# A change to a kernel

A Trainium2 kernel in Tile. Each change is traced through the code before it is run; then its result is given, and at the end why.

## The inputs

From the reference program:

~~~python
D_MODEL = 1024
BATCH = 1
SEQ = 512
DEPTH = 1
HEAD_DIM = 64
ROPE_THETA = 500000.0
ROT_DIM = HEAD_DIM // 4
Q_BLOCK = 128
NEG_INF = -1e30
DIFF_HEADS = 4
DIFF_QK_DIM = HEAD_DIM
DIFF_V_DIM = 2 * HEAD_DIM
MLA_HEADS = 8
MLA_Q_RANK = 384
MLA_KV_RANK = 256
MLA_NOPE_DIM = 64
MLA_ROPE_DIM = 32
MLA_V_DIM = 64
DIL_PATTERNS = ((128, 1), (512, 4), (2048, 16))
DIL_GROUPS = len(DIL_PATTERNS)
DIL_HEADS = 4
DIL_QK_DIM = HEAD_DIM
DIL_V_DIM = 2 * HEAD_DIM
BRANCH_A = DIFF_HEADS * DIFF_V_DIM
BRANCH_B = MLA_HEADS * MLA_V_DIM
BRANCH_C = DIL_HEADS * DIL_V_DIM
N_BRANCHES = 3
IN_SIZES = (DIFF_HEADS * 2 * DIFF_QK_DIM, DIFF_HEADS * 2 * DIFF_QK_DIM, DIFF_HEADS * DIFF_V_DIM,
            MLA_Q_RANK, MLA_KV_RANK, MLA_ROPE_DIM,
            DIL_GROUPS * DIL_HEADS * DIL_QK_DIM, DIL_GROUPS * DIL_HEADS * DIL_QK_DIM,
            DIL_GROUPS * DIL_HEADS * DIL_V_DIM,
            N_BRANCHES * D_MODEL)
IN_WIDTH = int(sum(IN_SIZES))
N_EXPERTS = 16
TOP_K = 2
~~~

The reference program's inputs, by name, type and shape:

~~~text
x: float32 [1, 512, 1024]
positions: int32 [1, 512]
ln_in_g: float32 [1024]
ln_in_b: float32 [1024]
w_in: float32 [1, 1024, 8352]
b_gate: float32 [1, 3072]
lam_q1: float32 [1, 64]
lam_k1: float32 [1, 64]
lam_q2: float32 [1, 64]
lam_k2: float32 [1, 64]
diff_norm_g: float32 [1, 128]
mla_q_norm_g: float32 [1, 384]
mla_kv_norm_g: float32 [1, 256]
w_mla_qb: float32 [1, 384, 768]
w_mla_kvb: float32 [1, 256, 1024]
w_branch_a: float32 [1, 512, 1024]
w_branch_b: float32 [1, 512, 1024]
w_branch_c: float32 [1, 512, 1024]
w_out: float32 [1, 1024, 1024]
ln1_g: float32 [1, 1024]
ln1_b: float32 [1, 1024]
router_w: float32 [1024, 16]
router_bias: float32 [16]
w_exp_gate: float32 [1, 16, 1024, 256]
w_exp_up: float32 [1, 16, 1024, 256]
w_exp_down: float32 [1, 16, 256, 1024]
w_sh_gate: float32 [1, 1024, 256]
w_sh_up: float32 [1, 1024, 256]
w_sh_down: float32 [1, 256, 1024]
ln2_g: float32 [1, 1024]
ln2_b: float32 [1, 1024]
~~~

## The kernel

This version passes the check below. Parts that the changes do not touch are left out, as marked.

~~~python
import math
from contextlib import ExitStack
import concourse.bass as bass
import concourse.tile as tile
from concourse import mybir
from concourse._compat import with_exitstack
import concourse._compat as _compat
def _warn_once_fixed(msg, *args, **kwargs):
    pass
_compat.warn_once_per_call_stack = _warn_once_fixed
_compat.log.warn_once_per_call_stack = _warn_once_fixed
try:
    import concourse.bass as _b
    _b.log.warn_once_per_call_stack = _warn_once_fixed
except Exception:
    pass
F32 = mybir.dt.float32
FR = mybir.dt.float32r
BF = mybir.dt.bfloat16
I32 = mybir.dt.int32
AF = mybir.ActivationFunctionType
OP = mybir.AluOpType
AX = mybir.AxisListType
PSUM = bass.MemoryType.PSUM
DRAM = bass.MemoryType.DRAM
D = 1024
S = 512
NT = 4
KB = 8
NE = 16
NL = 2
CAP = 128
ALPHA = 2.0 ** 0.25
LAM_INIT = 0.8 - 0.6 * math.exp(-0.0)
WCH = 2048
NEG = -1e30
THETA = 500000.0
PLAN = "P0 P1 S0 A0 P2 S2 A1 P3 P4 S3 A2 P5 S5 A3 L0 L1 L2 N T Q0 H0 H1 Q1 H2 H3 Q2 H4 H5 Q3 H6 H7 P6 P7 S6 P8 S7 P9 C0 P10 S9 P11 S10 P12 C1 P13 S12 P14 S13 P15 C2 P16 S15 P17 S16 C3"
ORDER = ("u0 m u1 P20 P21 P30 a0 A0 P22 g0 P31 a1 A1 P23 g1 P32 T0 a2 A2 P33 b g2 a3 T1 A3 R0 M0 g3 R1 c T2 s0 N0 R2 f0 s1 T3 M1 R3 r N1 M2 f1 "
         "h0 N2 k o0 M3 i0 f2 h1 o1 N3 i1 S10 X f3 h2 S11 h3")
AFTER = {0: "o2 i2", 2: "D0", 4: "D1", 6: "D2", 8: "D3"}
class Recorder:
    def __init__(self, engine, ops):
        self.engine, self.ops = engine, ops
    def __getattr__(self, name):
        return lambda *a, **k: self.ops.append(lambda: getattr(self.engine, name)(*a, **k))
class Body:
    def __init__(self, ctx, tc, a, stop=None, dbg=None, cap=CAP):
        self.ctx, self.tc, self.nc, self.a = ctx, tc, tc.nc, a
        self.stop, self.dbg, self.cap = stop, dbg or {}, cap
        self.alt = 0
    def dump(self, name, ap):
        if name in self.dbg:
            self.nc.sync.dma_start(self.dbg[name], ap)
    def recip_sqrt(self, pool, v, eps, n):
        steps = self.recip_sqrt_steps(pool, v, eps, n)
        while True:
            try:
                next(steps)
            except StopIteration as r:
                return r.value
    def recip_sqrt_steps(self, pool, v, eps, n):
        nc = self.nc
        ve = pool.tile([128, n], F32, name="rs_v", bufs=4)
        y = pool.tile([128, n], F32, name="rs_y", bufs=4)
        t = pool.tile([128, n], F32, name="rs_t", bufs=4)
# ... lines 67 to 77 left out
        return y
    def mm3(self, out, lh, ll, rh, rl, start, stop):
        nc = self.nc
        nc.tensor.matmul(out, lh, rh, start=start, stop=False)
        nc.tensor.matmul(out, lh, rl, start=False, stop=False)
        nc.tensor.matmul(out, ll, rh, start=False, stop=stop)
    def slot_tile(self, kind):
        n = self.wn[kind]
        self.wn[kind] = (n + 1) % sum(b[kind] for _, *b in self.wps)
        for pool, *b in self.wps:
            if n < b[kind]:
                return pool.tile([128, self.wlen], FR if kind in (1, 2) else F32, name=f"w{kind}", bufs=b[kind])
            n -= b[kind]
    def wpools(self, wlen, *pools):
        self.wlen, self.wps, self.wn = wlen, list(pools), [0, 0, 0, 0]
    def wstart(self, src, n, kind=0):
        raw = self.slot_tile(kind)
        self.nc.sync.dma_start(raw[:, :n], src)
        return raw
    def wsplit(self, raw, n, steps=1, eng=None):
        hi, lo = self.slot_tile(1), self.slot_tile(2)
        for i in range(0, n, n // steps):
            cs = slice(i, i + n // steps)
            self.split(hi[:, cs], lo[:, cs], raw[:, cs], eng)
        return hi, lo
    def wload(self, src, n):
        return self.wsplit(self.wstart(src, n), n)
    def split(self, hi, lo, src, eng=None):
        nc = self.nc
        nc.scalar.activation(hi, src, AF.Copy)
        (eng or nc.vector).tensor_sub(lo, src, hi.bitcast(F32))
    def evac(self, out, src):
        self.alt ^= 1
        if self.alt:
            self.nc.scalar.activation(out, src, AF.Copy)
        else:
            self.nc.vector.tensor_copy(out, src)
    def mm_bank(self):
        return self.ps.tile([128, 512], F32, name="mm", bufs=2)
    def tr_bank(self):
        return self.ps.tile([128, 512], F32, name="tr", bufs=2)
    def sc_bank(self):
        return self.ps.tile([128, 512], F32, name="sc", bufs=2)
    def pv_bank(self):
        return self.ps.tile([128, 512], F32, name="pv", bufs=1)
    def consts(self):
        nc, tc, ctx = self.nc, self.tc, self.ctx
        cp = self.cp = ctx.enter_context(tc.tile_pool(name="consts", bufs=1))
        self.wctx = ExitStack()
        self.wp = self.wctx.enter_context(tc.tile_pool(name="w", bufs=2))
        self.wpools(1024, (self.wp, 2, 3, 3, 0))
        self.ps = ctx.enter_context(tc.tile_pool(name="psum", bufs=1, space=PSUM))
        self.dp = ctx.enter_context(tc.tile_pool(name="dram", bufs=1, space=DRAM))
        self.pos = cp.tile([128, NT], I32, name="pos")
        nc.gpsimd.dma_start(self.pos, self.a["positions"])
        self.inv = cp.tile([128, 24], F32, name="inv")
        nc.gpsimd.dma_start(self.inv, self.a["inv_freq"].to_broadcast([128, 24]))
        self.jp = cp.tile([128, 128], I32, name="jp")
        nc.gpsimd.iota(self.jp, pattern=[[1, 128]], base=0, channel_multiplier=-1)
        self.idf = cp.tile([128, 128], F32, name="idf")
        nc.vector.tensor_scalar(self.idf, self.jp, 0.0, None, op0=OP.is_equal)
        self.idr = cp.tile([128, 128], FR, name="idr")
        nc.vector.tensor_scalar(self.idr, self.jp, 0.0, None, op0=OP.is_equal)
    def rope_tables(self):
        nc, cp = self.nc, self.cp
        W = 24
        posf = cp.tile([128, NT], F32, name="posf")
# ... lines 145 to 147 left out
        for n in ("ang", "k", "kh", "kl", "t", "u", "cos", "sin"):
            f[n] = (cp if n in ("cos", "sin") else self.t0).tile([128, NT, W], F32, name="rp_" + n)
        v = nc.vector
        sh = [128, NT, W]
        v.tensor_tensor(f["ang"], posf[:, :, None].to_broadcast(sh), inv[:, None, :].to_broadcast(sh), op=OP.mult)
        def rnd(out, src, scale):
            v.tensor_scalar(out, src, scale, None, op0=OP.mult)
            v.tensor_scalar(out, out, 12582912.0, None, op0=OP.add)
            v.tensor_scalar(out, out, -12582912.0, None, op0=OP.add)
# ... lines 157 to 172 left out
        PI = 3.1415925
# ... lines 174 to 180 left out
    def masks(self):
        nc, cp = self.nc, self.cp
        dm = self.jp
        mk = cp.tile([128, 9, 128], BF, name="mk")
        ta = self.t0.tile([128, 128], F32, name="mk_a")
        tb = self.t0.tile([128, 128], F32, name="mk_b")
        def band(out, lo, hi):
            nc.vector.tensor_scalar(ta, dm, float(lo), None, op0=OP.is_lt)
            nc.vector.tensor_scalar(tb, dm, float(hi), None, op0=OP.is_gt)
            nc.vector.tensor_add(ta, ta, tb)
            nc.vector.tensor_scalar(out, ta, NEG, None, op0=OP.mult)
# ... lines 192 to 199 left out
        ki = self.t0.tile([128, 128], I32, name="mk_i")
# ... lines 201 to 203 left out
    def vectors(self):
        nc, cp, a = self.nc, self.cp, self.a
        def cols(name, n):
            t = cp.tile([128, n], F32, name="v_" + name)
            nc.gpsimd.dma_start(t, a[name])
            return t
# ... lines 210 to 215 left out
        lam = self.t0.tile([128, 4, 64], F32, name="lam")
        nc.gpsimd.dma_start(lam, a["lam"].to_broadcast([128, 256]))
        pr = self.t0.tile([128, 2, 64], F32, name="lam_p")
        nc.vector.tensor_mul(pr, lam[:, 0:4:2, :], lam[:, 1:4:2, :])
        sm = cp.tile([128, 2], F32, name="lam_s")
        nc.vector.reduce_sum(sm, pr, axis=AX.X)
        nc.scalar.activation(sm, sm, AF.Exp)
        self.nlam = cp.tile([128, 1], F32, name="nlam")
        nc.vector.tensor_sub(self.nlam, sm[:, 1:2], sm[:, 0:1])
        nc.vector.tensor_scalar(self.nlam, self.nlam, -LAM_INIT, None, op0=OP.add)
        self.ones = cp.tile([128, 128], F32, name="ones")
        nc.vector.memset(self.ones, 1.0 / 128)
        self.eps6 = cp.tile([128, 1], F32, name="eps6")
        nc.vector.memset(self.eps6, 1e-6)
    def ln_norm(self, pool, x, gb):
        nc = self.nc
        st = pool.tile([128, 2, 6], F32, name="ln_st", bufs=2)
        for i in range(2):
            nc.vector.bn_stats(st[:, i, :], x[:, i * 512:(i + 1) * 512])
        mv = pool.tile([128, 2], F32, name="ln_mv", bufs=2)
        nc.vector.bn_aggr(mv, st)
        rs = self.recip_sqrt(pool, mv[:, 1:2], 1e-5, 1)
        nm = pool.tile([128, 1], F32, name="ln_nm", bufs=2)
        nc.vector.scalar_tensor_tensor(nm, mv[:, 0:1], -1.0, rs, op0=OP.mult, op1=OP.mult)
        nc.scalar.activation(x, x, AF.Identity, scale=rs, bias=nm)
        nc.vector.tensor_mul(x, x, gb[:, 0])
        nc.gpsimd.tensor_add(x, x, gb[:, 1])
    def to_T(self, x, c, hi, lo):
        nc = self.nc
        for g in range(2):
            p = self.tr_bank()
            for k in range(4):
                kb = 4 * g + k
                nc.tensor.transpose(p[:, k * 128:(k + 1) * 128], x[:, kb * 128:(kb + 1) * 128], self.idf)
            sl = slice(c * 128, (c + 1) * 128)
            pv = p.rearrange("p (a b) -> p a b", a=4)
            self.split(hi[:, 4 * g:4 * g + 4, sl], lo[:, 4 * g:4 * g + 4, sl], pv)
    def ln_in(self):
        nc, tc, a = self.nc, self.tc, self.a
        self.xctx = ExitStack()
        xp = self.xctx.enter_context(tc.tile_pool(name="xnT", bufs=1, side="right", reuse_waits="tile"))
        self.xh = xp.tile([128, KB, S], FR, name="xh")
        self.xl = xp.tile([128, KB, S], FR, name="xl")
        self.octx = ExitStack()
        self.op = self.octx.enter_context(tc.tile_pool(name="outs", bufs=1, side="right", reuse_waits="tile"))
        self.xn_dram = self.dp.tile([NT, 128, D], F32, name="xn_dram")
        with tc.tile_pool(name="ln0", bufs=1) as lp:
            xs = []
            xin = a["x"].rearrange("(i c) d -> c i d", c=NT)
            for c in range(NT):
                xt = lp.tile([128, D], F32, name="x_in", bufs=NT)
                nc.sync.dma_start(xt, xin[c])
                xs.append(xt)
            gb = lp.tile([128, 2, D], F32, name="gb")
            nc.sync.dma_start(gb, a["ln_in"].to_broadcast([128, 2 * D]))
            for c in range(NT):
                x = xs[c]
# ... lines 273 to 275 left out
    def proj(self, src, ncols, use):
        n = 4 * ncols
        W = [[t[:, :n].rearrange("p (k n) -> p k n", k=4) for t in self.wload(src[:, i * n:(i + 1) * n], n)]
             for i in range(2)]
        for c2 in range(2):
            p = self.mm_bank().rearrange("p (c n) -> p c n", c=2)
            for l in range(2):
                c = 2 * c2 + l
                for kb in range(KB):
                    sl = slice(c * 128, (c + 1) * 128)
                    self.mm3(p[:, l, :ncols], self.xh[:, kb, sl], self.xl[:, kb, sl], W[kb // 4][0][:, kb % 4, :],
                             W[kb // 4][1][:, kb % 4, :], kb == 0, kb == KB - 1)
            use(c2, p[:, :, :ncols])
    def rope(self, q, nh, off, half, coff):
        g = self.nc.gpsimd
        sh = [128, NT, nh, half]
        cs = self.cos[:, :, None, coff:coff + half].to_broadcast(sh)
        sn = self.sin[:, :, None, coff:coff + half].to_broadcast(sh)
        x1 = q[:, :, :, off:off + half]
        x2 = q[:, :, :, off + half:off + 2 * half]
        t = [self.qp.tile([128, 128], F32, name=f"rt{i}", bufs=1)[:, :NT * nh * half]
             .rearrange("p (c h d) -> p c h d", c=NT, h=nh) for i in range(4)]
        g.tensor_tensor(t[0], x1, cs, op=OP.mult)
        g.tensor_tensor(t[1], x2, sn, op=OP.mult)
        g.tensor_tensor(t[2], x2, cs, op=OP.mult)
        g.tensor_tensor(t[3], x1, sn, op=OP.mult)
        g.tensor_tensor(x1, t[0], t[1], op=OP.subtract)
        g.tensor_tensor(x2, t[2], t[3], op=OP.add)
    def qf(self):
        return self.qp.tile([128, NT, 256], F32, name="qf", bufs=3)
    def T(self):
        return self.ap.tile([128, S], FR, name="T", bufs=16)
    def V(self):
        return self.ap.tile([128, 2, NT, 128], FR, name="V", bufs=4)
    def E(self):
        return self.ap.tile([128, 768], F32, name="e", bufs=4)
    def small(self, n, name):
        return self.ap.tile([128, n], F32, name=name, bufs=6)
    def stack_T(self, u, kind):
        nc = self.nc
        hl = self.ap.tile([128, NT, 3, 64], FR, name="hl", bufs=2)
# ... lines 317 to 334 left out
        def use(c2, p):
            if n_u:
                self.evac(qf[:, 2 * c2:2 * c2 + 2, :w], p[:, :, :w])
            for i, V in enumerate(v_tiles):
                sl = slice(w + 128 * i, w + 128 * (i + 1))
                self.split(V[:, 0, 2 * c2:2 * c2 + 2, :], V[:, 1, 2 * c2:2 * c2 + 2, :], p[:, :, sl])
# ... lines 341 to 345 left out
    def stacks(self, qf, kinds):
        return [self.stack_T(qf[:, :, u, :], k) for u, k in enumerate(kinds)]
    def softmax_exp(self, src, out, nmax, scale, rsum):
        nc = self.nc
        sm = self.small(1, "sm")
        nc.scalar.activation(out, src, AF.Exp, bias=nmax, scale=scale, accum_out=sm)
        nc.vector.reciprocal(rsum, sm)
    def pt_tiles(self):
        return (self.ap.tile([128, 1536], FR, name="pth", bufs=2), self.ap.tile([128, 1536], FR, name="ptl", bufs=2))
    def p_T(self, e, l, pth, ptl):
        nc = self.nc
        p = self.tr_bank()
        for kb in range(NT):
            nc.tensor.transpose(p[:, kb * 128:(kb + 1) * 128], e[:, kb * 128:(kb + 1) * 128], self.idf)
        hv = pth[:, :1024].rearrange("p (k n) -> p k n", k=NT)[:, :, l * 128:(l + 1) * 128]
        lv = ptl[:, :1024].rearrange("p (k n) -> p k n", k=NT)[:, :, l * 128:(l + 1) * 128]
        self.split(hv, lv, p.rearrange("p (k n) -> p k n", k=NT))
# ... lines 363 to 389 left out
    def kinds(self, n):
        return ("qqqk", "kk", "")[n % 3] if n >= 6 else "" if n % 3 == 1 else "qqkk"
# ... lines 392 to 394 left out
        for half in range(2):
# ... lines 396 to 428 left out
        nc.scalar.activation(sq, ms, AF.Ln, bias=self.eps6)
        nc.scalar.activation(sq, sq, AF.Exp, scale=-0.5)
        nc.vector.scalar_tensor_tensor(o, o, self.dng, sq, op0=OP.mult, op1=OP.mult)
        nc.gpsimd.dma_start(self.out_dram[h], o)
    def latent_proj(self, i):
        if i == 0:
            t = self.cq = self.qf()
        elif i == 1:
            t = self.cq2 = self.qf()[:, :, :128]
            self.kr = self.ap.tile([128, NT, 32], F32, name="kr", bufs=1)
        else:
            t = self.ckv = self.qf()
        def use(c2, p):
            cs = slice(2 * c2, 2 * c2 + 2)
            self.evac(t[:, cs], p[:, :, :t.shape[2]])
            if i == 1:
                self.evac(self.kr[:, cs], p[:, :, 128:160])
# ... lines 446 to 448 left out
    def latent_norm(self):
        nc = self.nc
        ss = self.ap.tile([128, 3, NT], F32, name="b_ss", bufs=1)
# ... lines 452 to 457 left out
        rs = self.recip_sqrt(self.ap, ss[:, 0:2].rearrange("p a b -> p (a b)"), 1e-6, 2 * NT)
# ... lines 459 to 474 left out
    def b_proj(self, pr):
# ... lines 476 to 482 left out
        V = self.V()
# ... lines 484 to 503 left out
        scale = 96 ** -0.5
# ... lines 505 to 514 left out
        for half in range(2):
# ... lines 516 to 540 left out
    def attn_c(self, h, q, k, Vs):
        nc = self.nc
        pv = self.pv_bank()
        for half in range(2):
# ... lines 545 to 587 left out
        if h == 3:
            t = self.ap.tile([128, 1536], FR, name="pth", bufs=2)
# ... lines 590 to 595 left out
    def attention(self):
        tc = self.tc
        self.out_dram = self.dp.tile([12, 128, S], F32, name="out_dram")
        self.g_dram = self.dp.tile([3, 8, 2, 128, S], F32, name="g_dram")
        with tc.tile_pool(name="attn", bufs=1, reuse_waits="tile") as self.ap, \
                tc.tile_pool(name="qf", bufs=1, reuse_waits="tile") as self.qp:
# ... lines 602 to 610 left out
    def side_weights(self, src):
        raw = self.wp.tile([128, 1024], F32, name="graw", bufs=1)
        self.nc.sync.dma_start(raw, src)
        hi, lo = [self.wp.tile([128, 1024], FR, name=n, bufs=1) for n in ("ghi", "glo")]
        self.split(hi, lo, raw)
        return hi, lo
    def gm_bank(self):
        return self.ps.tile([128, 512], F32, name="gm", bufs=1)
    def gate(self, e, j):
        nc = self.nc
        n = 8 * e + j
        hi, lo = [t.rearrange("p (k n) -> p k n", k=KB) for t in self.side_weights(self.a["w_gate"][n])]
        p = self.gm_bank()
        for kb in range(KB):
            self.mm3(p, hi[:, kb], lo[:, kb], self.xh[:, kb], self.xl[:, kb], kb == 0, kb == KB - 1)
        t = self.ap.tile([128, S], F32, name="gt", bufs=2)
        nc.scalar.activation(t, p, AF.Tanh, scale=0.5, bias=self.hbg[:, n:n + 1])
        return t
    def store_gates(self, e):
        for j in range(8):
            self.nc.gpsimd.dma_start(self.g_dram[e, j, 0], self.gate(e, j))
    def branch_out(self, e, k):
        raw = self.ap.tile([128, S], F32, name="gt", bufs=2)
        self.nc.sync.dma_start(raw, self.out_dram[4 * e + k])
        hi, lo = [self.op.tile([128, S], FR, name=n, bufs=4) for n in ("och", "ocl")]
        self.split(hi, lo, raw)
        return hi, lo
    def branch_mm(self, p, j, w, outs, ks):
        cs = slice(j % 2 * 128, (j % 2 + 1) * 128)
        w = [t[:, :1024].rearrange("p (k n) -> p k n", k=4) for t in w]
        for k in ks:
            self.mm3(p, w[0][:, k, cs], w[1][:, k, cs], *outs[k], k == 0, k == 3)
    def gated(self, p, t, u=None):
        self.nc.vector.scalar_tensor_tensor(t, t, 1.0, p, op0=OP.add, op1=OP.mult)
        if u is not None:
            self.nc.gpsimd.tensor_add(t, t, u)
    def store_branch(self, e):
        nc = self.nc
        outs = [self.branch_out(e, k) for k in range(4)]
        for j in range(8):
            if j % 2 == 0:
                w = self.side_weights(self.a["w_br"][e, j // 2])
            t = self.ap.tile([128, S], F32, name="gt", bufs=2)
            nc.sync.dma_start(t, self.g_dram[e, j, 0])
            u = None
            if e:
                u = self.ap.tile([128, S], F32, name="gt", bufs=2)
# ... lines 658 to 662 left out
    def last_branch(self):
# ... lines 664 to 668 left out
        def begin(j):
# ... lines 670 to 675 left out
            else:
                g[j] = [self.ap.tile([128, S], F32, name="gt", bufs=2) for _ in range(2)]
# ... lines 678 to 693 left out
    def mix(self):
        nc, tc, a = self.nc, self.tc, self.a
        def pool(name, ctx=self.ctx, **kw):
            return ctx.enter_context(tc.tile_pool(name=name, bufs=1, reuse_waits="tile", **kw))
        self.lnp = pool("ln")
        self.xp = pool("xT")
        xp = pool("x1")
        self.x1 = [xp.tile([128, D], F32, name=f"x1{c}") for c in range(NT)]
        self.wp = pool("w2")
        self.wpools(WCH, (self.wp, 3, 4, 4, 1))
        self.yp = pool("ys")
# ... lines 705 to 707 left out
        self.gb1 = pool("gb1", gctx).tile([128, 2, D], F32, name="gb1")
# ... lines 709 to 714 left out
        W = {}
        self.st = [self.lnp.tile([128, 4, 6], F32, name=f"st{c}") for c in range(NT)]
        def wout(q):
            W[q] = [t.rearrange("p (k n) -> p k n", k=KB) for t in self.wsplit(raw[q], WCH, 1 if q else 4)]
        def part(q, c):
            p = self.mm_bank()
            sl = slice(c * 128, (c + 1) * 128)
            for kb in range(KB):
                self.mm3(p[:, :256], self.xh[:, kb, sl], self.xl[:, kb, sl], W[q][0][:, kb], W[q][1][:, kb], kb == 0,
                         kb == KB - 1)
            xs = self.x1[c][:, q * 256:(q + 1) * 256]
            nc.vector.scalar_tensor_tensor(xs, xs, ALPHA, p[:, :256], op0=OP.mult, op1=OP.add)
            nc.vector.bn_stats(self.st[c][:, q], xs)
# ... lines 728 to 736 left out
        self.rest = lambda: self.region(part, gctx, pool)
    def region(self, part, gctx, pool):
        nc, a = self.nc, self.a
        shw, xT, ps, hs, hT, oh, ix = [], {}, {}, {}, {}, {}, {}
# ... lines 741 to 788 left out
                def use(half, y):
                    xs = x[:, half * 512:(half + 1) * 512]
                    nc.vector.scalar_tensor_tensor(xs, xs, ALPHA, y, op0=OP.mult, op1=OP.add)
# ... lines 792 to 814 left out
    def run(self, order):
        for s in order.split():
            self.token(s[0], int(s[1:] or 0))
    def token(self, t, n):
        self.region_step(t, n)
    def estart(self, e, ks):
        self.eraw.setdefault(e, {}).update({k: self.wstart(self.a["w_exp"][e, k], WCH, k // 2 * 3) for k in ks})
    def esplit(self, e, k, eng=None):
        self.eW.setdefault(e, {})[k] = self.wsplit(self.eraw[e][k], WCH, eng=eng)
    def moe_loads(self):
        nc, a, rp = self.nc, self.a, self.lnp
        self.rw = rp.tile([128, KB, 16], F32, name="rw")
        nc.gpsimd.dma_start(self.rw, a["router_w"])
        self.rb = rp.tile([128, NE], F32, name="rb")
        nc.gpsimd.dma_start(self.rb, a["router_bias"].to_broadcast([128, NE]))
    def moe_consts(self):
        nc, rw, rp = self.nc, self.rw, self.lnp
        self.rhl = rp.tile([128, KB, 32], FR, name="rhl")
        nc.vector.tensor_copy(self.rhl[:, :, 0:16], rw)
        nc.vector.tensor_sub(self.rhl[:, :, 16:32], rw, self.rhl[:, :, 0:16].bitcast(F32))
        self.lg = rp.tile([128, NT, NE], F32, name="lg")
        it = self.xp.tile([128, 256], F32, name="h", bufs=2)[:, :128].bitcast(I32)
        nc.gpsimd.iota(it, pattern=[[1, 128]], base=1, channel_multiplier=0)
        self.itf = rp.tile([128, 128], F32, name="itf")
        nc.gpsimd.tensor_copy(self.itf, it)
        self.Lm = rp.tile([128, 128], BF, name="Lm")
        nc.vector.tensor_scalar(self.Lm, self.jp, 0.0, None, op0=OP.is_gt)
        self.on = rp.tile([128, 128], BF, name="on")
        nc.vector.memset(self.on, 1.0)
        self.pw = rp.tile([128, NE], F32, name="pw")
        nc.vector.tensor_scalar(self.pw, self.itf[:, :NE], -1.0, NE + 1.0, op0=OP.mult, op1=OP.add)
        self.eb = rp.tile([128, NE], F32, name="eb")
        nc.vector.tensor_scalar(self.eb, self.itf[:, :NE], float(CAP), -float(CAP), op0=OP.mult, op1=OP.add)
        self.tk = rp.tile([128, NT, 2], BF, name="tk")
        pi = rp.tile([128, 1], I32, name="pi")
# ... lines 850 to 853 left out
        self.x1_dram = self.dp.tile([S, D], F32, name="x1_dram")
        self.ys_dram = self.dp.tile([(NE - NL) * CAP, D], F32, name="ys_dram")
    def ln1_norm(self, c):
        nc, x = self.nc, self.x1[c]
        mv = self.lnp.tile([128, 2], F32, name="ln_mv", bufs=2)
        nc.vector.bn_aggr(mv, self.st[c])
        rs = self.recip_sqrt(self.lnp, mv[:, 1:2], 1e-5, 1)
        nm = self.lnp.tile([128, 1], F32, name="ln_nm", bufs=2)
        nc.vector.scalar_tensor_tensor(nm, mv[:, 0:1], -1.0, rs, op0=OP.mult, op1=OP.mult)
        self.rs1[c] = rs, nm
    def ln1_apply(self, c):
        nc, x = self.nc, self.x1[c]
        rs, nm = self.rs1[c]
        for i in range(2):
            cs = slice(i * 512, (i + 1) * 512)
            nc.scalar.activation(x[:, cs], x[:, cs], AF.Identity, scale=rs, bias=nm)
    def ln1_scale(self, c):
        nc, x, gb = self.nc, self.x1[c], self.gb1
        for i in range(2):
            cs = slice(i * 512, (i + 1) * 512)
            nc.vector.tensor_mul(x[:, cs], x[:, cs], gb[:, 0, cs])
            (nc.vector if c == NT - 1 else nc.gpsimd).tensor_add(x[:, cs], x[:, cs], gb[:, 1, cs])
    def ln1_logits(self, c, xh, xl):
        nc = self.nc
        p = self.pv_bank()
        for kb in range(KB):
            nc.tensor.matmul(p[:, :32], xh[:, kb], self.rhl[:, kb], start=(kb == 0), stop=False)
            nc.tensor.matmul(p[:, :16], xl[:, kb], self.rhl[:, kb, 0:16], start=False, stop=(kb == KB - 1))
        t = self.lnp.tile([128, NE], F32, name="lgt", bufs=2)
        nc.vector.tensor_copy(t, p[:, 16:32])
        nc.vector.tensor_add(self.lg[:, c], p[:, 0:16], t)
    def route(self, tiles):
        nc, v = self.nc, self.nc.vector
        n = len(tiles)
        ts = slice(tiles[0], tiles[0] + n)
        new = self.lnp.tile
        def R(*sh):
            self.cnt = getattr(self, "cnt", 0) + 1
            return new([128, *sh], F32, name=f"r{self.cnt}")
        if tiles[0] == 0:
            for k in ("rs", "o1", "o2", "sel"):
                setattr(self, k, new([128, NT, NE], BF if k == "sel" else F32, name="r_" + k))
        s, o1, o2 = [t[:, ts] for t in (self.rs, self.o1, self.o2)]
        b = R(n, NE)
        nc.scalar.activation(s, self.lg[:, ts], AF.Exp, scale=-1.0)
        v.tensor_scalar(s, s, 1.0, None, op0=OP.add)
        v.reciprocal(s, s)
        v.tensor_add(b, s, self.rb[:, None, :].to_broadcast([128, n, NE]))
        g = b.rearrange("p c (g k) -> p (c g) k", k=4)
        P = R(4 * n, 6)
# ... lines 904 to 907 left out
        v.reduce_max(gs.rearrange("p c g -> p (c g)"), P, axis=AX.X)
        def first_max(o, src, m, op=OP.is_equal, scale=None):
            sh = list(src.shape)
            w = self.pw[:, None, :sh[2]].to_broadcast(sh)
            mx = R(n)
            if n == 1:
                v.reduce_max(mx, src, axis=AX.X)
                v.scalar_tensor_tensor(o[:, 0], src[:, 0], mx, self.pw[:, :sh[2]], op0=OP.is_equal, op1=OP.mult)
                v.reduce_max(mx, o, axis=AX.X)
                v.tensor_scalar(o[:, 0], o[:, 0], mx, scale, op0=op, op1=OP.mult if scale else OP.bypass)
                return
            v.reduce_max(mx, src, axis=AX.X)
            v.tensor_tensor(o, src, mx[:, :, None].to_broadcast(sh), op=OP.is_equal)
            v.tensor_tensor(o, o, w, op=OP.mult)
            v.reduce_max(mx, o, axis=AX.X)
            v.tensor_tensor(o, o, mx[:, :, None].to_broadcast(sh), op=op)
            if scale:
                v.tensor_scalar(o, o, scale, None, op0=OP.mult)
        first_max(pen, gs, None, OP.not_equal, -1e30)
        v.tensor_tensor(g, g, pen.rearrange("p c g -> p (c g)")[:, :, None].to_broadcast([128, 4 * n, 4]), op=OP.add)
        first_max(o1, b, None)
        v.scalar_tensor_tensor(b, o1, -3e30, b, op0=OP.mult, op1=OP.add)
        first_max(o2, b, None)
        v.tensor_add(self.sel[:, ts], o1, o2)
    def route_ranks(self):
        nc, v, sel = self.nc, self.nc.vector, self.sel
        p = self.pv_bank()
        for c in range(NT):
            o = p[:, c * NE:(c + 1) * NE]
            for k in range(c):
                nc.tensor.matmul(o, self.on, sel[:, k], start=(k == 0), stop=False)
            nc.tensor.matmul(o, self.Lm, sel[:, c], start=(c == 0), stop=True)
        for k in range(NT):
            nc.tensor.matmul(p[:, 64:64 + NE], self.on, sel[:, k], start=(k == 0), stop=(k == NT - 1))
        self.rkm = self.lnp.tile([128, NT, NE], F32, name="r_rkm")
        v.scalar_tensor_tensor(self.rkm.rearrange("p a b -> p (a b)"), p[:, :64], 1.0,
                               sel.rearrange("p a b -> p (a b)"), op0=OP.add, op1=OP.mult)
        self.rk = self.lnp.tile([128, 5, NE], F32, name="r_rk")
        nc.scalar.activation(self.rk.rearrange("p a b -> p (a b)"), p[:, :80], AF.Copy)
    def route_late(self):
        self.late = []
        v, g = [Recorder(e, self.late) for e in (self.nc.vector, self.nc.gpsimd)]
        rk, s, o1, o2 = self.rk[:, :NT], self.rs, self.o1, self.o2
        def R(*sh, dt=F32):
            self.cnt += 1
            return self.lnp.tile([128, *sh], dt, name=f"r{self.cnt}")
# ... lines 954 to 956 left out
        v.tensor_copy(far, ok)
        v.memset(far[:, :, NE - NL:], 0.0)
        v.tensor_add(se, rk, self.eb[:, None, :].to_broadcast([128, NT, NE]))
        v.tensor_mul(se, se, far)
        w = [R(NT), R(NT)]
        self.slot = []
# ... lines 963 to 973 left out
        self.w = []
        self.wlast = R(NL, NT)
        for k, o in enumerate((o1, o2)):
            v.tensor_mul(w[k], w[k], tot)
            l = self.wlast if k == 0 else R(NL, NT)
            lt = l.rearrange("p e c -> p c e")
            v.tensor_mul(lt, o[:, :, NE - NL:], ok[:, :, NE - NL:])
            v.tensor_tensor(lt, lt, w[k][:, :, None].to_broadcast([128, NT, NL]), op=OP.mult)
            if k:
                v.tensor_add(self.wlast, self.wlast, l)
            v.tensor_mul(u, o, far)
            f = R(NT)
# ... lines 986 to 991 left out
        for k, o in enumerate((o1, o2)):
            v.tensor_mul(u, o, ok)
            v.tensor_tensor(u, u, w[k][:, :, None].to_broadcast([128, NT, NE]), op=OP.mult)
            if k == 0:
                v.tensor_copy(ov, u)
            else:
                v.tensor_add(ov, ov, u)
        self.over_dram = self.dp.tile([NE, 128, NT], F32, name="over_dram")
# ... lines 1000 to 1003 left out
    def tick(self, n=1):
        for op in self.late[:n]:
            op()
        self.late = self.late[n:]
    def gather_oh(self, e):
        oh = self.ep.tile([128, NT, 128], BF, name="ohx", bufs=2)
        self.nc.vector.tensor_tensor(oh, self.itf[:, None, :].to_broadcast([128, NT, 128]),
                                     self.rkm[:, :, e, None].to_broadcast([128, NT, 128]), op=OP.is_equal)
        return oh
    def gather_ix(self, oh):
        p = self.pv_bank()
        for c in range(NT):
            self.nc.tensor.matmul(p[:, :2], oh[:, c], self.tk[:, c], start=(c == 0), stop=(c == NT - 1))
        return p
    def gather_rows(self, p):
        nc = self.nc
        f = self.ep.tile([128, 1], F32, name="ixf", bufs=3)
        nc.vector.reduce_sum(f, p[:, :2], axis=AX.X)
        ix = self.ep.tile([128, 1], I32, name="ix", bufs=3)
        nc.vector.tensor_copy(ix, f)
        xg = self.ep.tile([128, D], F32, name="xg", bufs=3)
        nc.gpsimd.indirect_dma_start(out=xg, out_offset=None, in_=self.x1_dram,
                                     in_offset=bass.IndirectOffsetOnAxis(ap=ix[:, :1], axis=0))
        return xg
    def x_T(self, x, pool=None):
        xh, xl = [(pool or self.xp).tile([128, KB, 128], FR, name=n, bufs=1 if pool else 2) for n in ("xgh", "xgl")]
        self.to_T(x, 0, xh, xl)
        return xh, xl
    def ffn_in(self, xh, xl, W, p=None, kbs=range(KB)):
        p = self.mm_bank() if p is None else p
        for kb in kbs:
            w = [t.rearrange("p (k n) -> p k n", k=4) for t in W[kb // 4]]
            self.mm3(p, xh[:, kb], xl[:, kb], w[0][:, kb % 4], w[1][:, kb % 4], kb == 0, kb == KB - 1)
        return p
    def ffn_act(self, p):
        nc = self.nc
        h = self.xp.tile([128, 256], F32, name="h", bufs=2)
        nc.scalar.activation(h, p[:, :256], AF.Silu)
        nc.vector.tensor_mul(h, h, p[:, 256:])
        return h
    def ffn_hT(self, h):
        nc = self.nc
        t = self.tr_bank()
        for k in range(2):
            nc.tensor.transpose(t[:, k * 128:(k + 1) * 128], h[:, k * 128:(k + 1) * 128], self.idf)
        hT = self.xp.tile([128, 2, 128], F32, name="hT", bufs=6)
        nc.scalar.activation(hT, t[:, :256].rearrange("p (a b) -> p a b", a=2), AF.Copy)
        return hT
    def ffn_out(self, hT, w, use):
        w = w.rearrange("p (k n) -> p k n", k=2)
        for half in range(2):
            y = self.sc_bank()
            cs = slice(half * 512, (half + 1) * 512)
            for k in range(2):
                self.nc.tensor.matmul(y, hT[:, k], w[:, k, cs], start=k == 0, stop=k == 1)
            use(half, y)
    def ffn(self, xh, xl, W, use):
        self.ffn_out(self.ffn_hT(self.ffn_act(self.ffn_in(xh, xl, W))), W[2], use)
    def ffn_weights(self, src):
        return [self.wload(src[i], WCH) for i in range(2)] + [self.wstart(src[2], WCH, 3)]
    def overflow(self):
        nc, a = self.nc, self.a
        with self.tc.For_i(0, NE, 1) as e:
            g = self.ep.tile([128, NT], F32, name="over_g", bufs=1)
            nc.sync.dma_start(g, self.over_dram[bass.ds(e, 1)].rearrange("e p c -> p (e c)"))
            W = self.ffn_weights([a["w_exp"][bass.ds(e, 1), i].rearrange("e p n -> p (e n)") for i in range(3)])
            for c in range(NT):
                x = self.ep.tile([128, D], F32, name="xg", bufs=3)
                nc.sync.dma_start(x, self.x1_dram[c * 128:(c + 1) * 128])
                xh, xl = self.x_T(x)
                def use(half, y):
                    xs = self.x1[c][:, half * 512:(half + 1) * 512]
                    nc.vector.scalar_tensor_tensor(xs, y, g[:, c:c + 1], xs, op0=OP.mult, op1=OP.add)
                self.ffn(xh, xl, W, use)
    def experts(self):
        nc = self.nc
        xg, W, split = self.xg, self.eW, self.esplit
        xT, hT = self.exT, {}
        self.yl, self.ohT = {}, {}
        def out(e):
            if e >= NE - NL:
                t = self.slot_tile(2)
                self.yl[e] = (t[:, :D], t[:, D:])
                def use(half, y):
                    cs = slice(half * 512, (half + 1) * 512)
                    self.split(self.yl[e][0][:, cs], self.yl[e][1][:, cs], y)
            else:
                ys = self.yp.tile([128, D], F32, name="ys", bufs=2)
                def use(half, y):
                    nc.scalar.activation(ys[:, half * 512:(half + 1) * 512], y, AF.Copy)
            self.ffn_out(hT.pop(e), self.eraw[e][2], use)
            if e < NE - NL:
                nc.gpsimd.dma_start(self.ys_dram[e * CAP:(e + 1) * CAP], ys)
        self.route_late()
        for e in range(NE):
            nxt = e + 1 if e + 1 < NE else None
            oh = None
            if e + 3 < NE:
                self.estart(e + 3, range(3))
            p = self.ffn_in(*xT.pop(e), W[e])
            if nxt and e:
                for k in range(2):
                    split(nxt, k)
                    self.tick()
            if e + 3 < NE:
                oh = self.gather_oh(e + 3)
                self.tick()
            self.run(AFTER.get(e, ""))
            late = e + 3 - NL if NE <= e + 3 < NE + NL else None
            if late is not None:
                oh = self.last_oh(late)
            h = self.ffn_act(p)
            self.tick()
            if nxt:
                xT[nxt] = self.x_T(xg.pop(nxt))
            if e:
                out(e - 1)
            if nxt is None:
                rows = self.back()
            hT[e] = self.ffn_hT(h)
            self.tick()
            if late is not None:
                self.last_T(late, oh)
            elif oh is not None:
                oh = self.gather_ix(oh)
            if oh is not None and late is None:
                xg[e + 3] = self.gather_rows(oh)
            if e == 10:
                self.tick(99)
        self.combine(rows, range(2))
        out(NE - 1)
        self.combine(rows, range(2, NT))
        self.yt = {(0, half): self.to_tokens(0, half) for half in range(2)}
    def back(self):
        rows = []
        for c in range(NT):
            ys = self.slot_tile(0 if c < 3 else 1).bitcast(F32).rearrange("p (k n) -> p k n", k=2)
            for k in range(2):
                self.nc.gpsimd.indirect_dma_start(
                    out=ys[:, k], out_offset=None, in_=self.ys_dram,
                    in_offset=bass.IndirectOffsetOnAxis(ap=self.slot[k][:, c:c + 1], axis=0))
            rows.append(ys)
        return rows
    def combine(self, rows, tiles):
        nc = self.nc
        for c in tiles:
            x = self.x1[c]
            for k in range(2):
                y, w = rows[c][:, k], self.w[k][:, c:c + 1]
                if c == NT - 1:
                    nc.scalar.activation(y, y, AF.Copy, scale=w)
                    nc.gpsimd.tensor_add(x, x, y)
                else:
                    nc.vector.scalar_tensor_tensor(x, y, w, x, op0=OP.mult, op1=OP.add)
    def last_oh(self, e):
        nc = self.nc
        w = self.yp.tile([128, NT, 128], F32, name="ohw", bufs=1)
        for c in range(NT):
            nc.vector.tensor_scalar(w[:, c], self.itf, self.rkm[:, c, e, None], self.wlast[:, e - NE + NL, c, None],
                                    op0=OP.is_equal, op1=OP.mult)
        return w
    def last_T(self, e, w):
        p = self.pv_bank()
        for c in range(NT):
            self.nc.tensor.transpose(p[:, c * 128:(c + 1) * 128], w[:, c], self.idf)
        if not self.ohT:
            self.ohs = self.slot_tile(0).bitcast(FR).rearrange("p (e k n) -> p e k n", e=NL, k=2)
        self.ohT[e] = [self.ohs[:, e - NE + NL, k] for k in range(2)]
        self.split(*self.ohT[e], p)
    def to_tokens(self, c, half):
        y = (self.mm_bank() if half else self.sc_bank()) if c else self.pv_bank() if half else self.gm_bank()
        ts, cs = slice(c * 128, (c + 1) * 128), slice(half * 512, (half + 1) * 512)
        for e in range(NE - NL, NE):
            oh, ys = self.ohT[e], self.yl[e]
            self.mm3(y, oh[0][:, ts], oh[1][:, ts], ys[0][:, cs], ys[1][:, cs], e == NE - NL, e == NE - 1)
        return y
    def ln2(self, gb):
        nc = self.nc
        out = self.a["out"].rearrange("(i c) d -> c i d", c=NT)
        chain, scale = {}, {}
        for c in range(NT + 1):
            small, big = chain.get(c - 1, iter(())), scale.get(c - 2, iter(()))
            if c < NT:
                st = self.lnp.tile([128, 2, 6], F32, name="ln_st", bufs=2)
                x = self.x1[c]
                chain[c] = self.ln_chain(x, st)
                scale[c] = self.ln_scale(x, gb, out[c], c == NT - 1)
            for half in range(2):
                if c < NT:
                    cs = slice(half * 512, (half + 1) * 512)
                    y = self.yt.pop((c, half), None)
                    nc.vector.tensor_add(x[:, cs], x[:, cs], self.to_tokens(c, half) if y is None else y)
                    self.step(small, 2)
                    nc.vector.bn_stats(st[:, half, :], x[:, cs])
                    self.step(big, 1)
                    self.step(small, 2)
                else:
                    self.step(small, 2)
                    self.step(big, 1)
            self.step(small, 99)
            self.step(big, 99)
        self.step(scale[NT - 1], 99)
    def step(self, ops, n):
        for _ in range(n):
            next(ops, None)
    def ln_chain(self, x, st):
        nc = self.nc
        mv = self.lnp.tile([128, 2], F32, name="ln_mv", bufs=2)
        nc.vector.bn_aggr(mv, st)
        yield
        rs = yield from self.recip_sqrt_steps(self.lnp, mv[:, 1:2], 1e-5, 1)
        nm = self.lnp.tile([128, 1], F32, name="ln_nm", bufs=2)
        nc.vector.scalar_tensor_tensor(nm, mv[:, 0:1], -1.0, rs, op0=OP.mult, op1=OP.mult)
        for i in range(2):
            cs = slice(i * 512, (i + 1) * 512)
            nc.scalar.activation(x[:, cs], x[:, cs], AF.Identity, scale=rs, bias=nm)
    def ln_scale(self, x, gb, out, last):
        nc = self.nc
        for i in range(2):
            cs = slice(i * 512, (i + 1) * 512)
            nc.vector.tensor_mul(x[:, cs], x[:, cs], gb[:, 0, cs])
            (nc.vector if last else nc.gpsimd).tensor_add(x[:, cs], x[:, cs], gb[:, 1, cs])
            if last:
                nc.sync.dma_start(out[:, cs], x[:, cs])
            if i == 0:
                yield
        if not last:
            nc.sync.dma_start(out, x)
    def moe(self):
        nc, tc, a = self.nc, self.tc, self.a
        with tc.manual_schedule():
            self.rest()
            self.experts()
        gb2 = self.slot_tile(1).bitcast(F32).rearrange("p (k n) -> p k n", k=2)
        nc.sync.dma_start(gb2, a["ln2"].to_broadcast([128, 2 * D]))
        most = nc.values_load(self.most[0:1, 0:1], min_val=0, max_val=S,
                              skip_runtime_bounds_check_because="a count of tokens")
        with tc.If(most > self.cap):
            self.overflow()
        with tc.manual_schedule():
            self.ln2(gb2)
@with_exitstack
def hybrid_encoder_kernel(ctx: ExitStack, tc: tile.TileContext, a, stop=None, dbg=None, cap=CAP):
    b = Body(ctx, tc, a, stop, dbg, cap)
    b.consts()
    with tc.tile_pool(name="t0", bufs=1) as b.t0:
        b.ln_in()
        b.vectors()
        b.rope_tables()
        b.masks()
    b.attention()
    b.mix()
    b.moe()
# ... lines 1257 to 1266 left out
    def blk(*parts):
        b = np.concatenate([w[:, :, o:o + n] for o, n in parts], axis=2)
        return b.transpose(1, 0, 2).reshape(128, -1)
# ... lines 1270 to 1300 left out
    def gated(g, u, d):
        n = g.shape[0]
        gu = np.concatenate([g, u], axis=2).reshape(n, 2, 4, 128, 512).transpose(0, 1, 3, 2, 4).reshape(n, 2, 128, WCH)
        d = d.reshape(n, 1, 2, 128, D).transpose(0, 1, 3, 2, 4).reshape(n, 1, 128, WCH)
        return np.concatenate([gu, d], axis=1)
# ... lines 1306 to 1308 left out
def kernel(**inputs):
    import numpy as np
    import concourse.bacc as bacc
    from concourse.bass_utils import run_bass_kernel_spmd
    nc = bacc.Bacc("TRN2", target_bir_lowering=False, num_devices=1)
    arrays, aps = {}, {}
    for name, v in layout(inputs).items():
        arrays[f"in_{name}"] = v
        aps[name] = nc.dram_tensor(f"in_{name}", v.shape, mybir.dt.from_np(v.dtype), kind="ExternalInput").ap()
    aps["out"] = nc.dram_tensor("out_0", (S, D), F32, kind="ExternalOutput").ap()
    with tile.TileContext(nc, schedule_with_timeline_sim=True) as tc:
        hybrid_encoder_kernel(tc, aps)
    r = run_bass_kernel_spmd(nc, [arrays], core_ids=[0])
    return np.asarray(r.results[0]["out_0"]).reshape(1, S, D)
~~~

## The check

Each version is built for the chip and then run in the instruction-level simulator with its race detector on. The run must end, and the outputs must be finite and agree with the reference within bounds. A version can fail by a data race, a semaphore race, a deadlock, NaN or inf, wrong values, a read of memory that it has not written, or a refusal by the build. The simulator fills memory that was never written with NaN and refuses most reads of bytes that still belong to an earlier tile. Tile gives a tile its slot at its first write; tiles of one tag take their slots in the order in which the code first writes them, while other ready work may be reordered; a deadlock over slots is found when the kernel is built.

## Change 1, to the kernel above

~~~diff
--- before.py
+++ after.py
@@ -28,7 +28,7 @@
 NT = 4
 KB = 8
 NE = 16
-NL = 2
+NL = 3
 CAP = 128
 ALPHA = 2.0 ** 0.25
 LAM_INIT = 0.8 - 0.6 * math.exp(-0.0)
@@ -1079,14 +1079,17 @@
         nc = self.nc
         xg, W, split = self.xg, self.eW, self.esplit
         xT, hT = self.exT, {}
-        self.yl, self.ohT = {}, {}
+        self.yl, self.ohT, self.wsl, self.yt = {}, {}, {}, {}
         def out(e):
             if e >= NE - NL:
-                t = self.slot_tile(2)
-                self.yl[e] = (t[:, :D], t[:, D:])
+                t = self.slot_tile(1 if e == NE - 1 else 2)
+                hi, lo = self.yl[e] = (t[:, :D], t[:, D:])
+                w = self.wsl[e]
                 def use(half, y):
                     cs = slice(half * 512, (half + 1) * 512)
-                    self.split(self.yl[e][0][:, cs], self.yl[e][1][:, cs], y)
+                    nc.scalar.activation(hi[:, cs], y, AF.Copy, scale=w)
+                    nc.vector.scalar_tensor_tensor(lo[:, cs], y, w, hi[:, cs].bitcast(F32), op0=OP.mult,
+                                                   op1=OP.subtract)
             else:
                 ys = self.yp.tile([128, D], F32, name="ys", bufs=2)
                 def use(half, y):
@@ -1100,6 +1103,8 @@
             oh = None
             if e + 3 < NE:
                 self.estart(e + 3, range(3))
+            if e == NE - 2:
+                rows = self.back()
             p = self.ffn_in(*xT.pop(e), W[e])
             if nxt and e:
                 for k in range(2):
@@ -1112,14 +1117,16 @@
             late = e + 3 - NL if NE <= e + 3 < NE + NL else None
             if late is not None:
                 oh = self.last_oh(late)
+            if nxt is None:
+                self.combine(rows, range(2))
             h = self.ffn_act(p)
             self.tick()
+            if nxt is None:
+                self.combine(rows, range(2, 3))
             if nxt:
                 xT[nxt] = self.x_T(xg.pop(nxt))
             if e:
                 out(e - 1)
-            if nxt is None:
-                rows = self.back()
             hT[e] = self.ffn_hT(h)
             self.tick()
             if late is not None:
@@ -1130,14 +1137,18 @@
                 xg[e + 3] = self.gather_rows(oh)
             if e == 10:
                 self.tick(99)
-        self.combine(rows, range(2))
+        for half in range(2):
+            self.to_tokens(0, half, range(NE - NL, NE - 1))
         out(NE - 1)
-        self.combine(rows, range(2, NT))
-        self.yt = {(0, half): self.to_tokens(0, half) for half in range(2)}
+        self.combine(rows, range(3, NT))
+        self.to_tokens(1, 0, range(NE - NL, NE - 1))
+        for half in range(2):
+            self.to_tokens(0, half, range(NE - 1, NE))
+        self.to_tokens(1, 0, range(NE - 1, NE))
     def back(self):
         rows = []
         for c in range(NT):
-            ys = self.slot_tile(0 if c < 3 else 1).bitcast(F32).rearrange("p (k n) -> p k n", k=2)
+            ys = self.slot_tile(3 if c == 1 else 0).rearrange("p (k n) -> p k n", k=2)
             for k in range(2):
                 self.nc.gpsimd.indirect_dma_start(
                     out=ys[:, k], out_offset=None, in_=self.ys_dram,
@@ -1156,26 +1167,34 @@
                 else:
                     nc.vector.scalar_tensor_tensor(x, y, w, x, op0=OP.mult, op1=OP.add)
     def last_oh(self, e):
-        nc = self.nc
-        w = self.yp.tile([128, NT, 128], F32, name="ohw", bufs=1)
+        oh = self.yp.tile([128, NT, 128], F32, name="ohw", bufs=1)
+        self.nc.vector.tensor_tensor(oh, self.itf[:, None, :].to_broadcast([128, NT, 128]),
+                                     self.rkm[:, :, e, None].to_broadcast([128, NT, 128]), op=OP.is_equal)
+        return oh
+    def last_T(self, e, oh):
+        nc = self.nc
+        p, q = self.pv_bank(), self.gm_bank()
         for c in range(NT):
-            nc.vector.tensor_scalar(w[:, c], self.itf, self.rkm[:, c, e, None], self.wlast[:, e - NE + NL, c, None],
-                                    op0=OP.is_equal, op1=OP.mult)
-        return w
-    def last_T(self, e, w):
-        p = self.pv_bank()
+            nc.tensor.transpose(p[:, c * 128:(c + 1) * 128], oh[:, c], self.idf)
         for c in range(NT):
-            self.nc.tensor.transpose(p[:, c * 128:(c + 1) * 128], w[:, c], self.idf)
+            nc.tensor.matmul(q[:, :1], oh[:, c], self.wlast[:, e - NE + NL, c, None], start=c == 0, stop=c == NT - 1)
         if not self.ohT:
-            self.ohs = self.slot_tile(0).bitcast(FR).rearrange("p (e k n) -> p e k n", e=NL, k=2)
-        self.ohT[e] = [self.ohs[:, e - NE + NL, k] for k in range(2)]
-        self.split(*self.ohT[e], p)
-    def to_tokens(self, c, half):
-        y = (self.mm_bank() if half else self.sc_bank()) if c else self.pv_bank() if half else self.gm_bank()
+            self.ohs = self.slot_tile(0).bitcast(FR).rearrange("p (e n) -> p e n", e=4)
+        self.ohT[e] = self.ohs[:, e - NE + NL]
+        nc.scalar.activation(self.ohT[e], p, AF.Copy)
+        self.wsl[e] = self.lnp.tile([128, 1], F32, name="wsl", bufs=NL)
+        nc.vector.tensor_copy(self.wsl[e], q[:, :1])
+    def to_tokens(self, c, half, experts):
+        y = self.yt.get((c, half))
+        if y is None:
+            bank = (self.gm_bank, self.pv_bank, self.mm_bank, self.mm_bank, self.sc_bank, self.sc_bank, self.tr_bank,
+                    self.tr_bank)[2 * c + half]
+            y = self.yt[c, half] = bank()
         ts, cs = slice(c * 128, (c + 1) * 128), slice(half * 512, (half + 1) * 512)
-        for e in range(NE - NL, NE):
-            oh, ys = self.ohT[e], self.yl[e]
-            self.mm3(y, oh[0][:, ts], oh[1][:, ts], ys[0][:, cs], ys[1][:, cs], e == NE - NL, e == NE - 1)
+        for e in experts:
+            for part in self.yl[e]:
+                self.nc.tensor.matmul(y, self.ohT[e][:, ts], part[:, cs], start=e == NE - NL and part is self.yl[e][0],
+                                      stop=False)
         return y
     def ln2(self, gb):
         nc = self.nc
@@ -1186,15 +1205,17 @@
             if c < NT:
                 st = self.lnp.tile([128, 2, 6], F32, name="ln_st", bufs=2)
                 x = self.x1[c]
-                chain[c] = self.ln_chain(x, st)
+                chain[c] = self.ln_chain(c, st)
                 scale[c] = self.ln_scale(x, gb, out[c], c == NT - 1)
             for half in range(2):
                 if c < NT:
                     cs = slice(half * 512, (half + 1) * 512)
-                    y = self.yt.pop((c, half), None)
-                    nc.vector.tensor_add(x[:, cs], x[:, cs], self.to_tokens(c, half) if y is None else y)
+                    y = self.yt.get((c, half))
+                    if y is None:
+                        y = self.to_tokens(c, half, range(NE - NL, NE))
+                    nc.tensor.matmul(y, self.idf, x[:, cs], start=False, stop=True)
                     self.step(small, 2)
-                    nc.vector.bn_stats(st[:, half, :], x[:, cs])
+                    nc.vector.bn_stats(st[:, half, :], y)
                     self.step(big, 1)
                     self.step(small, 2)
                 else:
@@ -1206,8 +1227,8 @@
     def step(self, ops, n):
         for _ in range(n):
             next(ops, None)
-    def ln_chain(self, x, st):
-        nc = self.nc
+    def ln_chain(self, c, st):
+        nc, x = self.nc, self.x1[c]
         mv = self.lnp.tile([128, 2], F32, name="ln_mv", bufs=2)
         nc.vector.bn_aggr(mv, st)
         yield
@@ -1216,7 +1237,7 @@
         nc.vector.scalar_tensor_tensor(nm, mv[:, 0:1], -1.0, rs, op0=OP.mult, op1=OP.mult)
         for i in range(2):
             cs = slice(i * 512, (i + 1) * 512)
-            nc.scalar.activation(x[:, cs], x[:, cs], AF.Identity, scale=rs, bias=nm)
+            nc.scalar.activation(x[:, cs], self.yt[c, i], AF.Identity, scale=rs, bias=nm)
     def ln_scale(self, x, gb, out, last):
         nc = self.nc
         for i in range(2):
@@ -1240,6 +1261,8 @@
                               skip_runtime_bounds_check_because="a count of tokens")
         with tc.If(most > self.cap):
             self.overflow()
+        for c in range(NT):
+            nc.vector.tensor_copy(self.x1[c][:, :1], self.x1[c][:, :1])
         with tc.manual_schedule():
             self.ln2(gb2)
 @with_exitstack
~~~

### Trace

1. The diff, in order.
   - `NL` 2→3: `ys_dram` has 13·128 rows, `wlast` is [128,3,4], and the `far` mask covers experts 13–15.
   - `experts`: adds `wsl` and `yt`. `out` scales by `wsl[e]`, and expert 15's result goes to a kind 1 slot. `back()` moves to e=14. `combine` is spread out. `to_tokens` is split by expert.
   - `back`: kinds become 0,3,0,0.
   - `last_oh`: becomes a plain one-hot.
   - `last_T`: adds the gm bank, a matmul of one column, a single `ohT`, and tag `wsl`.
   - `to_tokens`: eight banks held in `yt`, left open with `stop=False`.
   - `ln2`/`ln_chain`: x1 is added on the PE, and statistics and scaling read PSUM.
   - `moe`: four self-copies of one column of x1.

2. Loop by hand with `late = e + 3 - NL if NE <= e + 3 < NE + NL else None`. e=12: e+3=15, an ordinary gather. e=13, 14, 15: late = 13, 14, 15. `last_T(13)` ends iteration 13, and `out(13)` runs in iteration 14. `last_T(14)` precedes `out(14)` at e=15, and `last_T(15)` precedes the final `out(15)`. So `w = self.wsl[e]` always exists by then. Three `wsl` tiles fit `bufs=NL`.

3. Is `ys_dram` complete when `back()` runs at e=14? Experts 0..12 are stored, the last by `out(12)` at e=13. Each store writes `e * CAP:(e + 1) * CAP`, so all 1664 rows are written. The indirect read has a tracked RAW on the DRAM tile. `self.slot` and `self.w` are finished by `tick(99)` at e=10. Some lines of `route_late` are left out; the printed masks use `NE - NL`.

4. Slots, kind 0. From e=12 the sequence is raw15_0, raw15_1, ohs (e=13), b0, b2, b3 (e=14). The total is at least the 3 of `(self.wp, 3, 4, 4, 1)`; any pools added in `region` are left out. Could b0 wait on a reader that comes later in the code? With three slots b0 needs `split(15, 0)`, issued later at e=14 on ACT and DVE. That split waits on the sync load of raw15 and on weight slots freed by `ffn_in(13)`; nothing in it waits on the Pool queue behind b0. No cycle results.

5. Kind 3: b1 follows the `w_exp` tiles of 13, 14 and 15. If few slots exist, b1 waits for matmuls of `out(13)` or `out(14)`. At e=15 DVE stands in `combine(rows, range(2))`, which needs b1. Does `out(14)`'s PE part need DVE first? It reads hT[14], made at e=14, and uses sc banks evacuated in `out(13)`, whose DVE part is before that `combine`. PE proceeds, so b1 arrives. With only one slot, eraw[15][2] itself would wait for `out(14)` and b1 for `out(15)`. `out(15)` needs `ffn_act(15)`, which sits behind `combine` on DVE: that would be a cycle. The slot count is partly unseen, but prefetch three ahead over kind 3 points to several; with two or more there is no cycle.

6. Kinds 1 and 2. Kind 2: lo14 ×2, lo15 ×2, yl13, yl14. With four slots yl13 takes a slot after `ffn_in(14)` and yl14 another. Kind 1: hi14 ×2, hi15 ×2, yl15, gb2; yl15 stands where the fourth row tile of `back` stood. In `overflow` the live tiles are yl13 and yl14 (kind 2), yl15 and gb2 (kind 1), and ohs (kind 0). Its weights need two of each, and 4, 4 and 3 in `wp` cover that. The rows are consumed by `combine` before it.

7. PSUM: mm 2 + tr 2 + sc 2 + pv 1 + gm 1 = 8 banks. `last_T` takes pv and gm, both released by `activation` and `tensor_copy`. Then yt(0,0)=gm, (0,1)=pv, (1,0)=one mm, all held across the `If`. Does `overflow` starve? It needs mm, tr and sc; one mm is free, and each `ffn_in` bank is released by `ffn_act`. In `ln2` the list gives mm, sc, sc, tr, tr for the other five, so all eight `yt` tiles are distinct.

8. Accumulation flags. `start=e == NE - NL and part is self.yl[e][0]`: the tuple from `hi, lo = self.yl[e] = (...)` is the one iterated, so identity holds once per bank, at expert 13. Later matmuls add. The Trainium skill's PSUM page says a `first_mm` clears only its own bank and that the bits persist; no other group enters a held bank, so groups open across the `If` keep their sums. The closing matmul has F32 `idf` and F32 x into the F32 bank, 512 columns, one bank exactly. The same form of F32 operands runs in `ffn_out`.

9. Values. `oh[token, slot]` is 0/1 since `rkm` is 0 when unselected and `itf` begins at 1. Matmul with `oh[:, c]` as lhsT and `wlast[:, i, c, None]` as [128,1] gives the weight of each slot, summed over four token tiles. Unused slots get weight 0. `ohT` is [slot, 512 tokens], exact in FR. hi = FR(y·w) and lo = y·w − hi keep the split. `ohs` as four parts of 512 fills 2048; the fourth is neither written nor read.

10. Operand rules. `activation(..., scale=w)` takes an SBUF [128,1], legal as in `combine`. The `scalar_tensor_tensor` has one PSUM tensor (y) and one SBUF tensor (hi), within VectorE's limit. FR outputs are written as FR. `bn_stats` reads one PSUM bank of 512. Pool's `tensor_add` touches only SBUF.

11. Collisions and order. In `use`, ACT and DVE both read y's bank, but DVE needs hi from ACT, so they are ordered. In `ln2` PE writes y, DVE reads it for `bn_stats`, and ACT reads it only after `rs`, which comes from both statistics. ACT overwrites x after the PE read of x, transitively and by tracked WAR. `x1[3]` is finished by Pool's add after `out(15)`, and the identity matmul carries that RAW. The self-copy of column 0 changes no value.

12. `ohw` has one buffer: `last_oh(14)` waits for PE's reads in `last_T(13)`, and PE does not wait on that DVE write before them. Its `ys` neighbour is unchanged. Space grows by `wsl` and some [NL,NT] tiles, about 160 bytes a partition.

13. Weighing: no fault was followed to a failure. The riskiest access is the earlier b1 gather in kind 3, closed by `eraw[e][2]` being released by PE matmuls that do not wait on `combine`, given at least two slots. Next is the open PSUM group across the `If`, closed by the distinct-bank list in `to_tokens`. The forecast is a pass, with the remainder on unseen pool counts.

Verdict before the run: it passes the check (chance of passing: 77 in 100).

### Result

The version deadlocked.

~~~text
DeadlockException: Deadlock detected!
Tile mm_10479 (needed by I-10432, BassTileConditionalBlock from kernel.py::1262) is waiting for a slot of tag 'mm' (without tag= or offset=, a tile's tag is its name) of pool 'psum' (bufs=2); only 1 of that tag's slots is held (by mm_10411), but this control-flow block can't start until as many are free as its body uses.
If the tiles on a line above must be live at the same time, raise bufs= for their tag or give some of them another tag.
  line 1342, in kernel: with tile.TileContext(nc, schedule_with_timeline_sim=True) as tc:
~~~

## Trying a fix

The message says that the conditional block needs both slots of tag `mm` free before it starts, and that `mm_10411` holds one. The block is `tc.If(most > self.cap)`, whose `overflow` calls `mm_bank` through `ffn_in` for four token tiles. The change added `self.to_tokens(1, 0, ...)` at the end of `experts`; entry 2 of its `bank` tuple is `mm_bank`. That sum is closed and read only in `ln2`, behind the block, so one of two slots never frees. Step 7 counted the one left as enough. No bank that `overflow` uses may be held there, and it uses both of `mm`, `tr` and `sc`; all eight banks are allotted, so `bufs` cannot grow. Only `gm` and `pv` may stay open, and token tile 0 has them. Tile 1 must therefore start in `ln2`.

~~~diff
--- before.py
+++ after.py
@@ -1142,8 +1142,6 @@
         out(NE - 1)
         self.combine(rows, range(3, NT))
-        self.to_tokens(1, 0, range(NE - NL, NE - 1))
         for half in range(2):
             self.to_tokens(0, half, range(NE - 1, NE))
-        self.to_tokens(1, 0, range(NE - 1, NE))
     def back(self):
         rows = []
~~~

Both `mm` slots are free at the `If`. In `ln2`, `self.yt.get((1, 0))` gives None, so `to_tokens` runs over experts 13 to 15 with its start flag at 13, and the two `mm` banks serve tile 1. Only `gm` and `pv` cross the block. The patch adds no tile. The remaining risk is a hidden fault: `yl[15]` and `gb2` now share kind 1 with the two tiles of `overflow`, which four slots just cover, and unseen pools may differ. Chance of passing: 83 in 100.

The patched version passed the check.

The run confirms that removing both early calls cures the fault for the check; the patched version was not run on a chip. It gives up token tile 1's start before the `If`. Correction: "must therefore start in `ln2`" holds only with `overflow` as printed, since it could pass an `sc` bank to `ffn_in` as `p`, which no run tried. "unseen pools may differ" rests on left-out lines; no shortage showed in the run.

## Why change 1 failed

The deciding rule comes from the message: a control-flow block "can't start until as many are free as its body uses". Slots of one tag are therefore counted for the block as a whole at its entry, and a tile that already holds one, that the body does not use and whose last use stands after the block counts against it throughout. Before the change, `yt` held only (0, 0) and (0, 1) across the conditional, in gm and pv, which `overflow` does not use.

On a chip. The build stops while the instructions are being ordered, so no program exists and nothing reaches a chip.

The trace in hindsight. Step 7 went wrong: "Does `overflow` starve? It needs mm, tr and sc; one mm is free, and each `ffn_in` bank is released by `ffn_act`." It saw the held mm bank, the `If` and the body's use of mm, then assumed that the body could run with one slot reused in turn. That treats the conditional like straight code. The printed code gives the numbers of tag mm; the demand that they be free at entry is the message's rule.

Step 8 holds for what it claims: "no other group enters a held bank" is about data, and says nothing of whether the block can start. Step 6 did compare whole-body needs with free slots for the weights, and the same count for PSUM would have shown the shortage. Step 13 is also wrong to call the open PSUM group across the `If` "closed by the distinct-bank list in `to_tokens`": distinct banks keep the sums apart but free no mm slot for the block, so its forecast falls with step 7. The patched version keeps two sums open across the block, in gm and pv, and passed.

To carry over. When a change keeps a tile that the body does not use live across a Tile conditional, subtract the slots so held of its tag from `bufs` and compare the rest with all the slots the body uses, not with the least it could run on. Holding tags the body never touches, as gm and pv here, does not reduce that count.
